# A change to a kernel

A Trainium2 kernel in raw Bass. Each change is traced through the code before it is run; then its result is given, and at the end why.

## The inputs

From the reference program:

~~~python
D_MODEL = 1024
BATCH = 1
SEQ = 1024
DEPTH = 1
DEC_BATCH = 8
DEC_SEQ = 1
PAST_LEN = 1024
PAGE_SIZE = 128
NSA_HEADS = 8
NSA_KV_HEADS = 2
NSA_GROUP = NSA_HEADS // NSA_KV_HEADS
HEAD_DIM = 64
CMP_BLOCK = 32
SEL_BLOCK = 64
TOP_N = 16
WINDOW = 512
N_KV_SLOTS = 4
QBLK = 64
SCALE = HEAD_DIM ** -0.5
NSA_WIDTH = NSA_HEADS * HEAD_DIM
KV_WIDTH = NSA_KV_HEADS * HEAD_DIM
HG_HEADS = 4
HG_DIM = 128
HG_WIDTH = HG_HEADS * HG_DIM
HG_CHUNK = 64
HG_SCALE = HG_DIM ** -0.5
REL_BUCKETS = 32
REL_MAX_DIST = 128
D_FF = 2816
CONV_W = 3
EPS = 1e-6
SPLITS = (NSA_WIDTH, 6 * KV_WIDTH, 3 * NSA_HEADS, HG_WIDTH, HG_WIDTH, HG_WIDTH, HG_WIDTH, 2 * D_MODEL)
SPLIT_IDX = tuple(int(v) for v in np.cumsum(SPLITS)[:-1])
C_IN = sum(SPLITS)
kernel_name = 'nsa_hgrn2_convffn_hybrid_step'
~~~

The reference program's inputs, by name, type and shape:

~~~text
x_prompt: float32 [1, 1024, 1024]
x_sample: float32 [8, 1, 1024]
cache_kv: float32 [1, 80, 128, 4, 2, 64]
page_table: int32 [8, 8]
state_kv_win: float32 [1, 8, 512, 2, 2, 64]
state_hgrn: float32 [1, 8, 4, 128, 128]
state_conv: float32 [1, 8, 2, 2816]
rel_table: float32 [32, 8]
hg_lb_logits: float32 [2, 512]
norm1_g: float32 [1, 1024]
w_in: float32 [1, 1024, 5400]
q_norm_g: float32 [1, 64]
k_norm_g: float32 [1, 3, 64]
phi_k_w1: float32 [1, 32, 64, 64]
phi_k_w2: float32 [1, 64, 64]
phi_v_w1: float32 [1, 32, 64, 64]
phi_v_w2: float32 [1, 64, 64]
hg_norm_g: float32 [1, 128]
w_nsa_out: float32 [1, 512, 1024]
w_hg_out: float32 [1, 512, 1024]
w_o: float32 [1, 1024, 1024]
norm2_g: float32 [1, 1024]
w_gate: float32 [1, 1024, 2816]
w_up: float32 [1, 1024, 2816]
conv_w: float32 [1, 3, 2816]
conv_b: float32 [1, 2816]
w_down: float32 [1, 2816, 1024]
~~~

## The kernel

This version passes the check below. Parts that the changes do not touch are left out, as marked.

~~~python
import concourse.bass as bass
from concourse import mybir
F32 = mybir.dt.float32
FR = mybir.dt.float32r
I32 = mybir.dt.int32
ALU = mybir.AluOpType
ACT = mybir.ActivationFunctionType
AX = mybir.AxisListType.X
P = 128
D = 1024
KD = D // P
SEQ = 1024
NS = 8
NT = SEQ + NS
TC = NT // 3
NTT = 9
HEADS, GROUPS, HD = 8, 2, 64
R = HEADS // GROUPS
HG = 512
# ... lines 20 to 25 left out
def rows(tt):
    return P if tt < 8 else NS
# ... lines 28 to 32 left out
        self.psum = nc.alloc_psum_tensor("psum", [P, 8, 512], F32)
# ... lines 34 to 36 left out
    def low(self, name, shape, dt=F32):
        size = 4
        for s in shape[1:]:
            size *= s
        size = (size + 31) // 32 * 32
        assert self.base + size <= self.top, (name, self.base + size - self.top)
        t = self.nc.alloc_sbuf_tensor_at(name, list(shape), dt, offset=self.base)
        self.base += size
        return t
# ... lines 46 to 53 left out
    def sem(self, name):
        self.n += 1
        s = self.nc.alloc_semaphore(f"{name}_{self.n}")
        self.open.append(s)
        return s
# ... lines 59 to 62 left out
def load_and_norm(c, io, tables, early):
# ... lines 64 to 75 left out
    sq, mv, iv, rt, scaled, raw_t, norm_t, raw_a, raw_v, hi, lo = (
# ... lines 77 to 81 left out
    with nc.Block() as block:
# ... lines 83 to 103 left out
        def _(act):
# ... lines 105 to 117 left out
            for tt in range(NTT):
# ... lines 119 to 126 left out
                act.activation(xt[:, tt % 3, 0:4, 0:n], four(raw_bank(tt, 0), n), ACT.Copy).then_inc(raw_a, 1)
# ... lines 128 to 133 left out
        def _(dve):
            dve.memset(c.ones[:, :], 1.0)
            def split(tt):
                n = rows(tt)
                for half in range(2):
                    dve.wait_ge(hi, 2 * tt + half + 1)
                    out = c.xl[:, 4 * half:4 * half + 4, tt * P:tt * P + n]
                    dve.tensor_tensor(out, four(norm_bank(tt, half), n),
                                      c.xh[:, 4 * half:4 * half + 4, tt * P:tt * P + n].bitcast(F32), ALU.subtract).then_inc(lo, 1)
            for tt in range(NTT):
                n = rows(tt)
                dve.wait_ge(sq, tt + 1)
# ... lines 146 to 165 left out
        def _(pe):
            pe.wait_ge(id_in, 16)
            def turn_raw(tt):
                n = rows(tt)
                pe.wait_ge(x_in[tt % 3], 16 * (tt // 3 + 1))
                for half in range(2):
                    if tt >= 2:
                        pe.wait_ge(raw_v if half else raw_a, tt - 1)
# ... lines 174 to 178 left out
            def turn_norm(tt):
                n = rows(tt)
                pe.wait_ge(scaled, tt + 1)
                for half in range(2):
                    if tt >= 2:
                        pe.wait_ge(lo, 2 * (tt - 2) + half + 1)
# ... lines 185 to 195 left out
            pe.wait_ge(raw_a, NTT)
            pe.wait_ge(raw_v, NTT)
            pe.wait_ge(lo, 2 * NTT)
            pe.transpose(c.psum[:, 4, 0:113], ctr[0:113, :], c.ident[0:113, 0:113]).then_inc(ct_t, 1)
# ... lines 200 to 205 left out
        mm = pe.matmul(out, wl, xh, start=False, stop=(last and k == n - 1))
# ... lines 207 to 211 left out
def finish(c, io, x_at, o_at):
# ... lines 213 to 233 left out
    sq = c.low("t_sq", [P, NT])
# ... lines 235 to 283 left out
    with nc.Block() as block:
# ... lines 285 to 337 left out
        def _(act):
            act.preload_act_table(ACT.Sigmoid)
            def high(u):
# ... lines 341 to 346 left out
                act.activation(wh[:, b, :, :], raw[:, b, :, :], ACT.Copy).then_inc(hi, 1)
            def y_high(u):
# ... lines 349 to 351 left out
                act.activation(wyh[:, u % 2, :, :], wy[:, u % 2, :, :], ACT.Copy).then_inc(y_hi, 1)
            def mixed_high(g, k):
                act.activation(oh[g][:, k, :], o_in[g][:, k, :], ACT.Copy).then_inc(o_hi, 1)
            def merged_high(ch):
                for t in range(3):
                    n = 3 * ch + t
                    act.wait_ge(merged, n + 1)
                    act.activation(mh[:, ch, cols(t)], sg[:, (3 * (KD + ch) + t) % 4, :], ACT.Copy).then_inc(m_hi, 1)
# ... lines 360 to 381 left out
            for w in range(NO):
                high(U0 + w + 1)
                act.wait_ge(bank_free[w % 2], w // 2 + 2)
                if w == 0:
                    act.activation(acc[:, :], x2[:, 0, :], ACT.Square).then_inc(squared, 1)
                else:
                    if w >= 2:
                        act.wait_ge(summed, w - 1)
                    act.activation(sq[:, :], x2[:, w, :], ACT.Square).then_inc(squared, 1)
                act.activation(gh[:, w, :], x2[:, w, :], ACT.Copy, scale=c.ct[:, 8 + w:9 + w]).then_inc(g_hi, 1)
            def high_in_loop(u, b, half):
                act.wait_ge(w_in[b], half * 16 + 16)
                act.wait_ge(prod[b], half + (1 - BASE))
                act.activation(wh[:, b, :, :], raw[:, b, :, :], ACT.Copy).then_inc(hi, 1)
            def tile(g, i, first):
                h0 = units[g] // 2
# ... lines 398 to 404 left out
                act.wait_ge(bank_free[0], i + (h0 + (2 - BASE)))
                act.activation(tail[:, bass.ds(i + t0, 1), :].rearrange("p a t -> p (a t)"), gate[:, SEQ:2 + NT],
                               ACT.Copy).then_inc(tail_d, 1)
# ... lines 408 to 412 left out
                act.activation(hh[:, bass.ds(i, 1), :].rearrange("p a t -> p (a t)"), hid[:, :], ACT.Copy).then_inc(hh_done, 1)
# ... lines 414 to 431 left out
        def _(dve):
# ... lines 433 to 438 left out
            def low(u, b):
                dve.wait_ge(hi, u + 1)
                dve.tensor_tensor(wl[:, b, :, :], raw[:, b, :, :], wh[:, b, :, :].bitcast(F32), ALU.subtract).then_inc(raw_free, 1)
# ... lines 442 to 479 left out
            for w in range(NO):
# ... lines 481 to 485 left out
                if w:
# ... lines 487 to 489 left out
                    dve.tensor_tensor(acc[:, :], acc[:, :], sq[:, :], ALU.add).then_inc(summed, 1)
# ... lines 491 to 499 left out
            def tile(g, i, first):
                h0 = units[g] // 2
# ... lines 502 to 508 left out
                dve.wait_ge(prod[0], i + (h0 + (2 - BASE)))
# ... lines 510 to 515 left out
                dve.wait_ge(bank_free[0], i + (h0 + (2 - BASE)))
# ... lines 517 to 519 left out
                dve.tensor_scalar(act_c[:, 0:SEQ], gate[:, 0:SEQ], col(W0), col(CB), ALU.mult, ALU.add).then_inc(cv, 1)
                dve.tensor_scalar(act_c[:, SEQ:NT], srow[:, 0, :], col(W0), col(CB), ALU.mult, ALU.add).then_inc(cv, 1)
# ... lines 522 to 536 left out
                dve.wait_ge(prod[1], i + (h0 + (2 - BASE)))
# ... lines 538 to 566 left out
        def _(pe):
# ... lines 568 to 621 left out
            def product(u, b, half, first=False):
                pe.wait_ge(raw_free, u + 3)
                pe.wait_ge(bank_free[b], half + (1 - BASE))
# ... lines 625 to 628 left out
            def down(u, b, half, g, n):
                pe.wait_ge(raw_free, u + 3)
                pe.wait_ge(bank_free[b], half + (1 - BASE))
# ... lines 632 to 637 left out
            for g, n in enumerate(FF_GROUPS):
                h0 = units[g] // 2
# ... lines 640 to 652 left out
def store_y(c, io, tail, r_at):
# ... lines 654 to 658 left out
    with nc.Block() as block:
        @block.tensor
        def _(pe):
            for tt in range(NTT):
                n = rows(tt)
                for half in range(2):
                    u = 2 * tt + half
                    if u >= 8:
                        pe.wait_ge(ev_v if half else ev_a, (u - 8) // 2 + 1)
# ... lines 668 to 676 left out
        def _(act):
            for tt in range(NTT):
# ... lines 679 to 682 left out
                act.activation(ys[0:n, tt % 3, 0:512], c.psum[0:n, (2 * tt) % 8, :], ACT.Copy).then_inc(ev_a, 1)
# ... lines 684 to 707 left out
def project_tokens(c, io, tag, tiles, act_tile, dve_tile, pe_tile, pool_tile, act_end, pe_end, pool_end, raw=None, w_in=None, sp_end=None):
# ... lines 709 to 720 left out
    with nc.Block() as block:
# ... lines 722 to 748 left out
        def _(act):
            def high(j):
                w = sum(x for _, x in tiles[j])
                for k in range(KD):
# ... lines 753 to 756 left out
                    act.activation(wh[:, k, 0:w], raw[:, q % 3, 0:w], ACT.Copy).then_inc(hi, 1)
# ... lines 758 to 766 left out
            def low(j):
                w = sum(x for _, x in tiles[j])
                for k in range(KD):
                    q = j * KD + k
                    dve.wait_ge(hi, q + 1)
                    dve.tensor_tensor(wl[:, k, 0:w], raw[:, q % 3, 0:w], wh[:, k, 0:w].bitcast(F32), ALU.subtract).then_inc(lo, 1)
# ... lines 773 to 801 left out
    after, c.base = c.base, spare
# ... lines 803 to 810 left out
def project_nsa(c, io, tables, spare, raw, w_in):
    after, c.base = c.base, spare
    c.low("raw_n_at", [P, 3, 512])
    sq = c.low("nsq", [P, 2, 512])
# ... lines 815 to 829 left out
    def act_values(act, n, tt, z):
# ... lines 831 to 833 left out
        act.activation(wk[0:m, n % 3, :], z, ACT.Copy).then_inc(cpy, 1)
        if n == NSTEP:
            evac(act, n - 1)
    def act_tile(act, n, j, tt, z):
# ... lines 838 to 843 left out
        act.activation(sq[0:m, n % 2, 0:b - a], z[:, a:b], ACT.Square).then_inc(sqd, 1)
        if j:
# ... lines 846 to 849 left out
            act.activation(wk[0:m, n % 3, 0:w], z[:, 0:w], ACT.Copy).then_inc(cpy, 1)
            if j == 1:
                act.activation(c.v_sel[0:m, tt, :], z[:, 384:512], ACT.Copy).then_inc(vcp, 1)
            else:
                act.activation(c.v_win[0:m, tt, :], z[:, 128:256], ACT.Copy).then_inc(vcp, 1)
                act.activation(c.gates[0:m, tt, :], z[:, 256:280], ACT.Copy).then_inc(vcp, 1)
# ... lines 856 to 859 left out
    def evac(act, n):
        j, tt = divmod(n, NTT)
# ... lines 862 to 865 left out
        if j == 0:
            act.activation(c.qt[:, :, tok], b[:, :, 0:m], ACT.Copy, scale=c.qg[:, 1:2]).then_inc(ev, 1)
        elif j == 1:
            if tt < 8:
                act.activation(c.kvct[:, :, tok], b[:, 0:2, 0:m], ACT.Copy)
            act.activation(c.kselt[:, tok], b[:, 2, 0:m], ACT.Copy).then_inc(ev, 1)
        else:
            act.activation(c.kwint[:, tok], b[:, 0, 0:m], ACT.Copy).then_inc(ev, 1)
    def dve_tile(dve, n, j, tt, z, z_free):
        if j == 3:
            dve.wait_ge(cpy, n - NTT + 1)
# ... lines 877 to 888 left out
        dve.tensor_reduce(s[:, 0, :], sq[0:m, n % 2, 0:b - a].rearrange("p (h d) -> p h d", h=h), AX, ALU.add).then_inc(red, 1)
# ... lines 890 to 905 left out
        else:
            dve.wait_ge(cpy, n - NTT + 1)
            o = wk[0:m, n % 3, a:b].rearrange("p (g d) -> p g d", g=GROUPS)
            dve.wait_ge(vcp, (n - NTT + 1) if j == 1 else 9 + 2 * (n - 2 * NTT + 1))
            dve.tensor_tensor(o, z[:, a:b].rearrange("p (g d) -> p g d", g=GROUPS),
                              s[:, 3, :].unsqueeze(2).to_broadcast([m, GROUPS, HD]), ALU.mult).then_inc(z_free, 1)
            dve.wait_ge(z_free, n + 1)
            dve.tensor_tensor(o, o, kg[0:m, j - 1, :].unsqueeze(1).to_broadcast([m, GROUPS, HD]), ALU.mult).then_inc(ready, 1)
    def transposes(pe, n):
        j, tt = divmod(n, NTT)
        m = rows(tt)
# ... lines 917 to 920 left out
        for i in cols:
            mm = pe.transpose(c.psum[:, 3 + n % 2, i * P:i * P + m], wk[0:m, n % 3, i * P:(i + 1) * P], c.ident[0:m, 0:m])
# ... lines 923 to 928 left out
    def pool_tile(pool, n, j, tt):
        m = rows(tt)
# ... lines 931 to 939 left out
        if j == 1:
            pool.wait_ge(ready, n + 1)
            pool.wait_ge(cpy, n - NTT + 1)
# ... lines 943 to 948 left out
        if j == 3:
            pool.wait_ge(cpy, n - NTT + 1)
            pool.dma_start(c.hv_dram[tt * P:tt * P + m, :], wk[0:m, n % 3, :]).then_inc(out[n % 3], 16)
# ... lines 952 to 968 left out
def pair_masks(np):
    s, t = np.arange(P)[:, None] % 32, np.arange(32)[None, :]
    fine, coarse = np.zeros((P, 4, 32), np.float32), np.zeros((P, 2, 16), np.float32)
    fine[:, 0, :] = s == t
    level = lambda m: (s // (2 * m) == t // (2 * m)) & (s % (2 * m) < m) & (t % (2 * m) >= m)
    for l, m in enumerate((1, 2, 4)):
        fine[:, 1 + l, :] = level(m)
    coarse[:, 0, :] = level(8)[:, [x for x in range(32) if x % 16 >= 8]]
    coarse[:, 1, :] = level(16)[:, 16:32]
    return fine, coarse
def recurrent_mixer(c, io):
    nc = c.nc
    low0 = c.base
    NH, NCH = 4, SEQ // P
# ... lines 983 to 989 stand in the diff
    at = c.low("r_at", [P, NCH, P])
    pm = c.low("r_pm", [P, 4, 256])
    pc = c.low("r_pc", [P, 2, NCH, 16])
    y = c.low("r_y", [P, 256])
    kd = c.low("r_kd", [P, NCH, P])
    S_ = c.low("r_states", [P, NCH, P])
    sq = c.low("r_sq", [P, SEQ])
    orow = c.low("r_o", [P, SEQ])
# ... lines 998 to 1014 stand in the diff
    hi, lo, p_done, p_free, f_raw, f_done, q_done, k_done = (
        c.sem("r_" + x) for x in ("hi", "lo", "p_done", "p_free", "f_raw", "f_done", "q_done", "k_done"))
    wq, wk, tot, level_done, fine_done, y_done, coarse_done, at_done = (
        c.sem("r_" + x) for x in ("wq", "wk", "tot", "level", "fine_m", "y", "coarse_m", "at"))
    k_turned, kd_done, upd, state, val, o_out, squared, summed, logged, root, normed = (
        c.sem("r_" + x) for x in ("k_turned", "kd", "upd", "state", "val", "o_out", "squared", "summed", "logged", "root", "normed"))
# ... lines 1021 to 1026 stand in the diff
    ob = c.psum[:, O:O + 2, :].rearrange("p b x -> p (b x)")
    tiles = [(kind, h) for h in range(NH) for kind in ("f", "q")] + [("g", h) for h in range(NH)]
    columns = {"f": C_HF, "q": C_HQ, "g": C_HGATE}
    w_v = io["w_in"][0].rearrange("(k p) n -> p k n", p=P)
    halves = lambda x, m: x[:, 0:SEQ].rearrange("p (b two m) -> p b two m", two=2, m=m)
    cols = lambda t: slice(t * TC, (t + 1) * TC)
# ... lines 1033 to 1036 left out
    with nc.Block() as block:
        @block.sync
        def _(sp):
            def load(u):
                kind, h = tiles[u]
                at0 = columns[kind] + h * P
                if u >= 2:
                    sp.wait_ge(lo, u - 1)
                sp.dma_start(raw[:, u % 2, :, :], w_v[:, :, at0:at0 + P]).then_inc(w_in[u % 2], 16)
            load(0)
# ... lines 1047 to 1055 stand in the diff
                if u in (6, 8, 10):
                    h = (u - 6) // 2
                    sp.wait_ge(state, NCH * (h + 1))
                    sp.dma_start(out_v[h], S_[:, NCH - 1, :]).then_inc(so, 16)
            sp.wait_ge(val, 3)
            for h in range(3):
                sp.dma_start(ss[h].rearrange("p (s v) -> p s v", s=NS), st_v[h]).then_inc(ss_in, 16)
            sp.wait_ge(state, NCH * NH)
            sp.dma_start(out_v[3], S_[:, NCH - 1, :]).then_inc(so, 16)
            for h in range(NH):
                sp.wait_ge(new_state, NS * (h + 1))
                sp.dma_start(so_v[h], ss[h].rearrange("p (s v) -> p s v", s=NS)).then_inc(es_out, 16)
            sp.wait_ge(so, 16 * NH)
            sp.wait_ge(es_out, 16 * NH)
        @block.tensor
        def _(pe):
            def level(h, i):
# ... lines 1073 to 1084 left out
                for ch in range(NCH):
                    b = ch * P
                    if i < 4:
                        for g in range(4):
                            x = slice(b + 32 * g, b + 32 * g + 32)
                            mm = pe.matmul(c.psum[32 * g:32 * g + 32, X + i // 2, 256 * (i % 2) + 32 * ch:256 * (i % 2) + 32 * ch + 32],
                                           K[:, x], Q[:, x], start=True, stop=True)
                    elif i < 6:
                        for g in range(4):
                            x = slice(b + 32 * g, b + 32 * g + 32)
                            to = Q[:, x].rearrange("p (a two m) -> p a two m", two=2, m=8)[:, :, 1, :] if i == 4 else Q[:, b + 32 * g + 16:b + 32 * g + 32]
                            o0 = 128 * (i - 4) + 16 * ch
                            mm = pe.matmul(c.psum[32 * g:32 * g + 32, X + 2, o0:o0 + 16], K[:, x], to, start=True, stop=True)
                    elif i == 6:
                        for g in (0, 2):
                            x = b + 32 * g
                            mm = pe.matmul(c.psum[32 * g:32 * g + 32, X + 2, 256 + 32 * ch:288 + 32 * ch], K[:, x:x + 32], Q[:, x + 32:x + 64],
                                           start=True, stop=True)
                    else:
                        mm = pe.matmul(c.psum[0:64, X + 3, 64 * ch:64 * ch + 64], K[:, b:b + 64], Q[:, b + 64:b + 128], start=True, stop=True)
                mm.then_inc(level_done, 1)
            def turn_keys(h):
                pe.wait_ge(wk, 7 * (h + 1))
                if h:
                    pe.wait_ge(logged, h)
                for ch in range(NCH):
                    mm = pe.transpose(ob[:, ch * P:(ch + 1) * P], k[:, h % 2, ch * P:(ch + 1) * P], c.ident[:, :])
                mm.then_inc(k_turned, 1)
# ... lines 1113 to 1119 stand in the diff
            def values(h):
                pe.wait_ge(at_done, 7 * (h + 1))
                pe.wait_ge(state, NCH * (h + 1))
                for ch in range(NCH):
                    o = ob[:, ch * P:(ch + 1) * P]
# ... lines 1125 to 1128 left out
            def norm_sums(h):
                pe.wait_ge(squared, h + 1)
                pe.wait_ge(o_out, h + 1)
                for b in range(2):
                    mm = pe.matmul(c.psum[:, O + b, :], c.ones[:, :], sq[:, b * 512:(b + 1) * 512], start=True, stop=True)
                mm.then_inc(summed, 1)
# ... lines 1135 to 1162 stand in the diff
            def slot(j):
                if 0 <= j < 12 * NH:
                    h, i = divmod(j, 12)
                    if i < 8:
                        level(h, i)
                    if i == 8:
                        turn_keys(h)
                    if i == 9:
                        update(h)
                    if i == 11:
                        values(h)
                if j in norm_slot:
# ... lines 1175 to 1185 stand in the diff
                u, t = divmod(n, 3)
                if half == 0:
                    if t == 0:
                        pe.wait_ge(lo, u + 1)
                    if n >= 2:
                        pe.wait_ge(p_free, n - 1)
                mm = three_pass(pe, c.psum[:, n % 2, 0:TC],
                                [(wh[:, u % 2, x, :], wl[:, u % 2, x, :], c.xh[:, x, cols(t)], c.xl[:, x, cols(t)])
                                 for x in range(4 * half, 4 * half + 4)], first=(half == 0), last=(half == 1))
                if half:
# ... lines 1196 to 1198 left out
        def _(act):
# ... lines 1200 to 1202 left out
            def high(u):
# ... lines 1204 to 1206 left out
                act.activation(wh[:, u % 2, :, :], raw[:, u % 2, :, :], ACT.Copy).then_inc(hi, 1)
            def evac(n):
# ... lines 1209 to 1212 left out
                if kind == "f":
                    if t == 0 and h >= 2:
                        act.wait_ge(state, NCH * (h - 1))
# ... lines 1216 to 1219 left out
                elif kind == "q":
                    if t == 0 and h >= 2:
                        act.wait_ge(val, h - 1)
                    if t == 2:
                        act.activation(q8[:, h, :], z[:, TC - NS:TC], ACT.Copy, scale=float(P) ** -0.5).then_inc(small, 1)
                    act.activation(q[:, h % 2, cols(t)], z, ACT.Copy, scale=float(P) ** -0.5).then_inc(q_done, 1)
# ... lines 1226 to 1232 left out
            def to_at(h, dst, src):
                act.activation(dst, src, ACT.Copy).then_inc(at_done, 1)
            def slot(j):
                if 0 <= j < 12 * NH:
                    h, i = divmod(j, 12)
                    if i == 8:
# ... lines 1239 to 1241 left out
                        for b in range(2):
                            act.activation(kd[:, 4 * b:4 * b + 4, :].rearrange("p c x -> p (c x)"), c.psum[:, O + b, :], ACT.Copy).then_inc(kd_done, 1)
                    if i == 9:
# ... lines 1245 to 1249 left out
                        for g in (0, 2):
                            g0 = 32 * g
                            to_at(h, at[g0:g0 + 32, :, g0 + 32:g0 + 64],
                                  c.psum[g0:g0 + 32, X + 2, 256:512].rearrange("p (c t) -> p c t", c=NCH))
                        act.wait_ge(level_done, 8 * h + 8)
                        to_at(h, at[0:64, :, 64:128], c.psum[0:64, X + 3, :].rearrange("p (c t) -> p c t", c=NCH))
                        act.wait_ge(y_done, 3 * (h + 1))
                        for g in range(4):
                            g0 = 32 * g
                            to_at(h, at[g0:g0 + 32, :, g0:g0 + 32], y[g0:g0 + 32, :].rearrange("p (c t) -> p c t", c=NCH))
                    if i == 11:
# ... lines 1261 to 1263 left out
                        act.activation(sq[:, :], orow[:, :], ACT.Square).then_inc(squared, 1)
# ... lines 1265 to 1267 left out
                    if h:
                        act.wait_ge(normed, h)
                    act.activation(rs[:, :], ob, ACT.Ln, bias=eps[:, 0:1], scale=1.0 / P).then_inc(logged, 1)
                    act.wait_ge(logged, h + 1)
                    act.activation(rs[:, :], rs[:, :], ACT.Exp, scale=-0.5).then_inc(root, 1)
# ... lines 1273 to 1283 stand in the diff
                if hb % 2:
                    evac(hb // 2)
                if hb % 6 == 2 and 2 <= hb // 6 + 1 < len(tiles):
                    high(hb // 6 + 1)
                slot(hb - 12)
            act.wait_ge(sum8, 1)
            act.activation(r8[:, :], c.psum[:, O + 1, 0:NH * NS], ACT.Ln, bias=eps[:, 0:1], scale=1.0 / P).then_inc(log8, 1)
            act.wait_ge(log8, 1)
# ... lines 1292 to 1305 stand in the diff
                if i >= 2:
                    pool.wait_ge(tot, 7 * h + i - 1)
                    pool.wait_ge(wk, 7 * h + i - 1)
                x, T = halves(k[:, h % 2, :], m), halves(f[:, h % 2, :], m)
                nb = SEQ // (2 * m)
                x, T = x[:, :, 0, :], T[:, :, 1, 0:1]
                pool.tensor_tensor(x, x, T.to_broadcast([P, nb, m]), ALU.mult).then_inc(wk, 1)
            def gate(n):
                m = n - 24
                h, t = divmod(m, 3)
                pool.wait_ge(g_prod, m + 1)
                if t == 0:
                    pool.wait_ge(normed, h + 1)
                w = TC if t < 2 else TC - NS
                if t == 2:
# ... lines 1321 to 1336 stand in the diff
                    gate(n)
                if hb % 12 == 6 and hb < 48:
                    keys(hb // 12)
# ... lines 1340 to 1347 stand in the diff
            lg = c.ct[:, 104:112].rearrange("p (r h) -> p r h", r=2)
            dve.tensor_tensor(lbt[:, 2, :], lg[:, 0, :], lg[:, 1, :], ALU.max).then_inc(lb_v, 1)
            dve.wait_ge(lb_v, 1)
            for r in range(2):
                dve.tensor_tensor(lbt[:, r, :], lg[:, r, :], lbt[:, 2, :], ALU.subtract).then_inc(lb_v, 1)
# ... lines 1353 to 1360 left out
            def low(u):
                dve.wait_ge(hi, u + 1)
                dve.tensor_tensor(wl[:, u % 2, :, :], raw[:, u % 2, :, :], wh[:, u % 2, :, :].bitcast(F32), ALU.subtract).then_inc(lo, 1)
            def forget(n):
                u, t = divmod(n, 3)
                kind, h = tiles[u]
                if kind == "f":
# ... lines 1368 to 1372 left out
                    if t == 2:
                        dve.wait_ge(f_done, 3 * (h + 1))
                        dve.tensor_scalar(f8[:, h, :], f[:, h % 2, SEQ:NT], 1.0, None, ALU.mult).then_inc(small, 1)
# ... lines 1376 to 1381 left out
            def step(h, i):
                dve.wait_ge(level_done, 8 * h + i + 1)
                Q, F = q[:, h % 2, :], f[:, h % 2, :]
                if i == 0:
                    dve.tensor_tensor(Q[:, 0:SEQ], Q[:, 0:SEQ], F[:, 0:SEQ], ALU.mult).then_inc(wq, 1)
                    return
                m = 1 << (i - 1)
                nb = SEQ // (2 * m)
# ... lines 1390 to 1393 left out
                dve.tensor_tensor(x, x, T[:, :, 0, 0:1].to_broadcast([P, nb, m]), ALU.mult).then_inc(wq, 1)
                dve.wait_ge(wq, 8 * h + i + 1)
                dve.tensor_tensor(T[:, :, 0, 0:1], T[:, :, 0, 0:1], T[:, :, 1, 0:1], ALU.mult).then_inc(tot, 1)
            def near(h):
                dve.wait_ge(level_done, 8 * h + 4)
                if h == 0:
                    dve.wait_ge(m_in, 32)
                dve.tensor_tensor(pm[:, :, :].rearrange("p l (c t) -> p l c t", c=NCH),
                                  xb(slice(0, 1024)).rearrange("p (l c t) -> p l c t", l=4, c=NCH),
                                  fine[:, :, :].unsqueeze(2).to_broadcast([P, 4, NCH, 32]), ALU.mult).then_inc(fine_done, 1)
            def near_sum(h):
# ... lines 1405 to 1407 left out
                dve.tensor_reduce(y[:, :], pm[:, :, :].rearrange("p l x -> p x l"), AX, ALU.add).then_inc(y_done, 1)
            def middle(h):
                dve.wait_ge(level_done, 8 * h + 7)
                dve.tensor_tensor(pc[:, :, :, :], xb(slice(1024, 1280)).rearrange("p (l c t) -> p l c t", l=2, c=NCH),
                                  coarse[:, :, :].unsqueeze(2).to_broadcast([P, 2, NCH, 16]), ALU.mult).then_inc(coarse_done, 1)
                dve.wait_ge(coarse_done, h + 1)
                dve.wait_ge(y_done, 3 * h + 1)
                to = y[:, :].rearrange("p (ca two m) -> p ca two m", two=2, m=8)[:, :, 1, :]
                dve.tensor_tensor(to, to, pc[:, 0, :, :].rearrange("p c (a m) -> p (c a) m", m=8), ALU.add).then_inc(y_done, 1)
                dve.wait_ge(y_done, 3 * h + 2)
                to = y[:, :].rearrange("p (c t) -> p c t", c=NCH)[:, :, 16:32]
                dve.tensor_tensor(to, to, pc[:, 1, :, :], ALU.add).then_inc(y_done, 1)
            def chain(h):
# ... lines 1421 to 1426 left out
                for ch in range(1, NCH):
                    dve.wait_ge(state, NCH * h + ch)
                    dve.scalar_tensor_tensor(out=S_[:, ch, :], in0=S_[:, ch - 1, :], scalar=f[:, h % 2, ch * P:ch * P + 1],
                                             in1=ob[:, ch * P:(ch + 1) * P], op0=ALU.mult, op1=ALU.add).then_inc(state, 1)
            def slot(j):
                if 0 <= j < 12 * NH:
# ... lines 1433 to 1446 left out
                if j - 3 in norm_slot:
# ... lines 1448 to 1450 left out
                    dve.scalar_tensor_tensor(out=c.o_hg[:, h, 0:SEQ], in0=orow[:, :], scalar=gn, in1=rs[:, :],
                                             op0=ALU.mult, op1=ALU.mult).then_inc(normed, 1)
                if 47 <= j < 51:
                    h = j - 47
                    dve.wait_ge(outer, h + 1)
                    if h == 0:
                        dve.wait_ge(ss_in, 16 * NH)
                        dve.wait_ge(small, 3 * NH)
                    for s in range(NS):
                        x = ss[h][:, s * P:(s + 1) * P]
# ... lines 1461 to 1466 stand in the diff
                if hb % 2:
                    forget(hb // 2)
                if hb % 6 == 3 and 2 <= hb // 6 + 1 < len(tiles):
                    low(hb // 6 + 1)
                slot(hb - 12)
            dve.wait_ge(root8, 1)
            dve.wait_ge(o8_done, 2)
            dve.scalar_tensor_tensor(out=o8[:, :], in0=o8[:, :], scalar=gn, in1=r8[:, :], op0=ALU.mult, op1=ALU.mult).then_inc(n8, 1)
            dve.wait_ge(n8, 1)
            dve.wait_ge(g8_done, NH)
            dve.tensor_tensor(c.o_hg[:, :, SEQ:NT], o8[:, :].rearrange("p (h s) -> p h s", h=NH), g8[:, :, :], ALU.mult)
# ... lines 1478 to 1485 left out
def position_constants(np):
# ... lines 1487 to 1493 left out
    one = np.concatenate([onehot(toe), onehot(cmpd), onehot(512 - np.arange(512)), onehot(np.array([0])),
                          onehot(SEQ - 31 - 32 * np.arange(32))], axis=1)
# ... lines 1496 to 1511 left out
class PositionTables:
    def __init__(self, c, io):
# ... lines 1514 to 1518 left out
        self.S = {x: c.sem("pt_" + x) for x in ("small", "mm", "v", "w", "all", "wts")}
    def weights(self, pool):
        c, io = self.c, self.io
        for kv, nm in enumerate(("k", "v")):
            for g in range(2):
                lo = slice(g * HD, (g + 1) * HD)
                pool.dma_start(c.w1[lo, kv, :, :], io[f"phi_{nm}_w1"][0].rearrange("j d e -> d j e")).then_inc(self.S["wts"], 16)
                pool.dma_start(c.w2[lo, kv, lo], io[f"phi_{nm}_w2"][0]).then_inc(self.S["wts"], 16)
    def pool(self, pool):
        c, io, S = self.c, self.io, self.S
        pool.dma_start(self.rel[:, :], io["rel_table"]).then_inc(S["small"], 16)
        pool.dma_start(self.one[:, :], io["c_one"][:, 0:ONE_C + 1024]).then_inc(S["small"], 16)
        pool.dma_start(self.cmask[:, :], io["c_masks"][:, 0:392]).then_inc(S["small"], 16)
        for g in range(2):
            lo, other = slice(g * HD, (g + 1) * HD), slice((1 - g) * HD, (2 - g) * HD)
            pool.memset(c.w2[lo, :, other], 0.0)
    def pool_later(self, pool):
        c, io, S = self.c, self.io, self.S
# ... lines 1537 to 1544 left out
        pool.dma_start(c.strip_dram, self.strip[:, :].unsqueeze(1).to_broadcast([HEADS, P, 384])).then_inc(S["w"], 16)
    def tensor(self, pe):
        c, S = self.c, self.S
        pe.wait_ge(S["small"], 48)
# ... lines 1549 to 1553 left out
        c, S = self.c, self.S
# ... lines 1555 to 1576 left out
class Compress:
    def __init__(self, c, tag, nb, src, ckt, cv, bank):
        self.c, self.nb, self.src, self.ckt, self.cv, self.bank = c, nb, src, ckt, cv, bank
        self.h = c.low("cmh" + tag, [P, 2, nb])
        self.sq = c.low("cmsq" + tag, [P, nb])
        self.t = c.low("cmt" + tag, [P, 3, nb])
        self.S = {x: c.sem("cm_" + x + tag) for x in ("p1", "h", "p2", "sq", "p3", "mv", "iv", "rt", "ck", "cv", "ckc")}
    def pe_first(self, pe, n, part=0, parts=1):
        S, nb = self.S, self.nb
# ... lines 1586 to 1597 left out
        S, nb, b2 = self.S, self.nb, self.bank + 1
# ... lines 1599 to 1606 left out
    def pe_third(self, pe, n):
        S, nb = self.S, self.nb
        pe.wait_ge(S["sq"], n + 1)
        pe.matmul(self.c.psum[:, self.bank + 1, 5 * nb:6 * nb], self.c.halves[:, :], self.sq[:, :], start=True, stop=True).then_inc(S["p3"], 1)
    def act_first(self, act, n):
        S, nb = self.S, self.nb
        act.wait_ge(S["p1"], n + 1)
        act.activation(self.h[:, :, :].rearrange("p a n -> p (a n)"), self.c.psum[:, self.bank, 0:2 * nb], ACT.Gelu_apprx_tanh).then_inc(S["h"], 1)
    def act_second(self, act, n):
        S, nb, b2 = self.S, self.nb, self.bank + 1
# ... lines 1617 to 1620 left out
        act.activation(self.cv(n), self.c.psum[0:32, b2, nb:5 * nb].rearrange("p (s x) -> p s x", x=P), ACT.Copy).then_inc(S["cv"], 1)
        act.wait_ge(S["cv"], n + 1)
        act.activation(self.sq[:, :], self.t[:, 2, :], ACT.Square).then_inc(S["sq"], 1)
    def act_third(self, act, n):
        S = self.S
# ... lines 1626 to 1628 left out
        S, nb = self.S, self.nb
# ... lines 1630 to 1636 left out
def attend_prompt(c, io):
# ... lines 1638 to 1669 left out
    ss = c.low("s_sel", [P, 2, 2, SEQ])
# ... lines 1671 to 1681 left out
    S = {x: c.sem("a_" + x) for x in ("init", "qk", "red", "ex", "tp", "ev_a", "ev_v", "pv", "rc", "gt", "om", "oa")}
# ... lines 1683 to 1728 left out
    with nc.Block() as block:
# ... lines 1730 to 1883 left out
        def _(act):
# ... lines 1885 to 1893 left out
            def evac(u, i):
# ... lines 1895 to 1897 left out
                if gr[0][0] == "r":
                    if u >= 2:
                        act.wait_ge(S["om"], u - 1)
                    act.activation(rsb[:, u % 2, :], c.psum[:, TB + G % 2, 0:3 * P], ACT.Copy).then_inc(S["ev_a"], 1)
# ... lines 1902 to 1905 left out
                act.activation(pt[0:m, G % 3, 0:len(gr) * P], c.psum[0:m, TB + G % 2, 0:len(gr) * P], ACT.Copy).then_inc(S["ev_a"], 1)
# ... lines 1907 to 1938 left out
def attend_samples(c, io):
# ... lines 1940 to 1942 left out
    NB = NS * 32
# ... lines 1944 to 1957 left out
    sq = nc.alloc_sbuf_tensor_at("s_sq", [P, NB], F32, offset=kwin_at + 12 * NB)
    S = {x: c.sem("d_" + x) for x in ("pg2", "w1v", "tp", "ea", "ev", "wt", "we", "sc", "p1", "h", "p2", "copied", "sq", "p3", "mv", "iv",
# ... lines 1960 to 1971 left out
    with nc.Block() as block:
# ... lines 1973 to 1986 left out
        def _(act):
            def evac(s):
# ... lines 1989 to 1991 left out
                act.activation(kst[:, s % 2, 0:512], c.psum[:, TB, :], ACT.Copy).then_inc(S["ea"], 1)
# ... lines 1993 to 2006 left out
            act.activation(t[:, 2, :], c.psum[:, 0, 0:NB], ACT.Copy).then_inc(S["copied"], 1)
            act.wait_ge(S["copied"], 1)
            act.activation(sq[:, :], t[:, 2, :], ACT.Square).then_inc(S["sq"], 1)
# ... lines 2010 to 2030 left out
        def _(pe):
# ... lines 2032 to 2057 left out
            def compress(first, last):
                for x in range(first, last):
# ... lines 2060 to 2063 left out
                    for n in range(4):
                        r32 = slice(32 * n, 32 * n + 32)
# ... lines 2066 to 2087 left out
            pe.wait_ge(S["sq"], 1)
            pe.matmul(c.psum[:, 3, 0:NB], c.halves[:, :], sq[:, :], start=True, stop=True).then_inc(S["p3"], 1)
# ... lines 2090 to 2108 left out
    with nc.Block() as block:
# ... lines 2110 to 2160 left out
        def _(dve):
# ... lines 2162 to 2200 left out
            dve.tensor_scalar(nw_[:, 0, :], c.dec[:, P + 24:P + 32], p_s[:, SEQ:SEQ + 1], None, ALU.mult).then_inc(T["ready"], 1)
# ... lines 2202 to 2207 left out
        def _(act):
# ... lines 2209 to 2214 left out
            for b in range(2):
                act.activation(pts[:, 4 * b:4 * b + 4, :].rearrange("p a n -> p (a n)"), c.psum[:, b, :], ACT.Copy).then_inc(T["ta"], 1)
            act.wait_ge(T["o"], 1)
            act.activation(osb[:, :, :].rearrange("p a x -> p (a x)"), c.psum[:, 3, 0:256], ACT.Copy).then_inc(T["oe"], 1)
# ... lines 2219 to 2225 left out
def program(nc, io):
    c = Core(nc)
    c.xt_dram = nc.dram_tensor("xt_copy", (P, KD * NT), F32, kind="Internal").ap()
    c.ident = c.low("ident", [P, P])
# ... lines 2230 to 2256 left out
    c.hv_dram = nc.dram_tensor("hv_copy", (NT, HG), F32, kind="Internal").ap()
# ... lines 2258 to 2300 left out
def constants():
    import numpy as np
    fine, coarse = pair_masks(np)
# ... lines 2304 to 2322 left out
~~~

## The check

Each version is built for the chip and then run in the instruction-level simulator with its race detector on. The run must end, and the outputs must be finite and agree with the reference within bounds. A version can fail by a data race, a semaphore race, a deadlock, NaN or inf, wrong values, a read of memory that it has not written, or a refusal by the build. The simulator fills memory that was never written with NaN and refuses most reads of bytes that still belong to an earlier tile.

## Change 1, to the kernel above

~~~diff
--- before.py
+++ after.py
@@ -983,7 +983,8 @@
     q = c.low("r_q", [P, 2, NT])
     f = c.low("r_f", [P, 2, NT])
     k = c.low("r_k", [P, 2, NT])
-    v = c.low("r_v", [P, NTT, HG])
+    v = c.low("r_v", [P, NCH, HG])
+    v8 = c.low("r_v8", [P, P])
     raw = c.low("r_raw", [P, 2, KD, P])
     wh = c.low("r_wh", [P, 2, KD, P], FR)
     wl = c.low("r_wl", [P, 2, KD, P], FR)
@@ -998,17 +999,17 @@
     rs = c.low("r_rs", [P, SEQ])
     sg = c.low("r_sg", [P, 2, TC])
     ss3 = c.low("r_ss3", [P, SEQ])
-    vma = c.low("r_vm", [NS, SEQ])
+    vm = c.low("r_vm", [P, SEQ])
     fine = c.low("r_fine", [P, 4, 32])
     coarse = c.low("r_coarse", [P, 2, 16])
-    f8, k8c, q8, g8 = (c.low("r_" + x, [P, NH, NS]) for x in ("f8", "k8c", "q8", "g8"))
-    k8 = kd[0:NS, 0:4, :].rearrange("p c x -> p (c x)")
+    f8, q8, g8 = (c.low("r_" + x, [P, NH, NS]) for x in ("f8", "q8", "g8"))
+    k8c = c.low("r_k8c", [P, NH, 32])
+    k8 = kd[:, 0, :]
     o8, s8, r8 = (c.low("r_" + x, [P, NH * NS]) for x in ("o8", "s8", "r8"))
     lbt = c.low("r_lbt", [P, 5, NH])
     eps = c.low("r_eps", [P, 1])
     lb, oml, gn = lbt[:, 3, :], lbt[:, 4, :], c.ct[:, 112:113]
     ss = [f[:, 0, 0:SEQ], k[:, 0, 0:SEQ], q[:, 0, 0:SEQ], ss3[:, :]]
-    vm = [vma[:, :], pm[0:NS, :, :].rearrange("p l x -> p (l x)")]
     w_in = [c.sem(f"r_w_in{i}") for i in range(2)]
     v_in, m_in, so, es_out, ss_in = (c.sem("r_" + x) for x in ("v_in", "m_in", "so", "es_out", "ss_in"))
     lb_v, lb_e, zeroed = c.sem("r_lb_v"), c.sem("r_lb_e"), c.sem("r_zeroed")
@@ -1021,6 +1022,7 @@
     g_sig, g_prod, g_mul, g8_done = (c.sem("r_" + x) for x in ("g_sig", "g_prod", "g_mul", "g8"))
     small, k8_t, k8_done, vm_done, outer, new_state, read, o8_done, sum8, log8, root8, n8 = (
         c.sem("r8_" + x) for x in ("small", "k8_t", "k8", "vm", "outer", "state", "read", "o8", "sum", "log", "root", "n"))
+    cleared, v8_in, read_a, read_v, read_t = (c.sem("r8_" + x) for x in ("cleared", "v8_in", "read_a", "read_v", "read_t"))
     HB = 72
     X, O = 2, 6
     xb = lambda n: c.psum[:, X:X + 4, :].rearrange("p b x -> p (b x)")[:, n]
@@ -1047,9 +1049,11 @@
             load(1)
             sp.dma_start(fine[:, :, :], io["c_fine"]).then_inc(m_in, 16)
             sp.dma_start(coarse[:, :, :], io["c_coarse"]).then_inc(m_in, 16)
-            for tt in range(NTT):
-                n = rows(tt)
-                sp.dma_start(v[0:n, tt, :], c.hv_dram[tt * P:tt * P + n, :]).then_inc(v_in, 16)
+            for tt in range(NCH):
+                sp.dma_start(v[:, tt, :], c.hv_dram[tt * P:(tt + 1) * P, :]).then_inc(v_in, 16)
+            sp.wait_ge(cleared, 2)
+            for h in range(NH):
+                sp.dma_start(v8[32 * h:32 * h + NS, :], c.hv_dram[SEQ:NT, h * P:(h + 1) * P]).then_inc(v8_in, 16)
             sp.dma_start(ss[3].rearrange("p (s v) -> p s v", s=NS), st_v[3]).then_inc(ss_in, 16)
             for u in range(2, len(tiles)):
                 load(u)
@@ -1113,7 +1117,7 @@
             def update(h):
                 pe.wait_ge(kd_done, 2 * (h + 1))
                 if h == 0:
-                    pe.wait_ge(v_in, 16 * NTT)
+                    pe.wait_ge(v_in, 16 * NCH)
                 for ch in range(NCH):
                     mm = pe.matmul(ob[:, ch * P:(ch + 1) * P], kd[:, ch, :], v[:, ch, h * P:(h + 1) * P], start=True, stop=True)
                 mm.then_inc(upd, 1)
@@ -1135,28 +1139,38 @@
             def sample_keys():
                 pe.wait_ge(small, 3 * NH)
                 pe.wait_ge(fine_done, NH)
-                for h in range(NH):
-                    mm = pe.transpose(c.psum[0:NS, X, h * P:(h + 1) * P], k8c[:, h, :], c.ident[:, :])
-                mm.then_inc(k8_t, 1)
-            def sample_outer(h):
-                pe.wait_ge(k8_done, 1)
-                pe.wait_ge(vm_done, h + 1)
-                if h == 0:
+                pe.transpose(c.psum[:, X, 0:P], k8c[:, :, :].rearrange("p h s -> p (h s)"), c.ident[:, :]).then_inc(k8_t, 1)
+            def sample_outer(h0):
+                if h0 == 0:
+                    pe.wait_ge(k8_done, 1)
+                    pe.wait_ge(vm_done, 1)
                     pe.wait_ge(at_done, 7 * NH)
                     pe.wait_ge(coarse_done, NH)
-                if h >= 2:
-                    pe.wait_ge(new_state, NS * (h - 1))
+                else:
+                    pe.wait_ge(new_state, NS * h0)
                 for j in range(2):
-                    mm = pe.matmul(c.psum[:, X + 2 * ((h + 1) % 2) + j, :], k8[:, h * P:(h + 1) * P], vm[h % 2][:, j * 512:(j + 1) * 512],
-                                   start=True, stop=True)
-                mm.then_inc(outer, 1)
-            def sample_read(h):
-                pe.wait_ge(new_state, NS * (h + 1))
-                if h == 0:
+                    for h in (h0, h0 + 1):
+                        r32 = slice(32 * h, 32 * h + 32)
+                        mm = pe.matmul(c.psum[:, X + 2 * ((h + 1) % 2) + j, :], k8[r32, :], vm[r32, j * 512:(j + 1) * 512],
+                                       start=True, stop=True)
+                        if j:
+                            mm.then_inc(outer, 1)
+            def sample_read(h0):
+                pe.wait_ge(new_state, NS * (h0 + 2))
+                if h0 == 0:
                     pe.wait_ge(logged, NH)
-                for s in range(NS):
-                    mm = pe.matmul(c.psum[:, O, h * NS + s:h * NS + s + 1], ss[h][:, s * P:(s + 1) * P], q8[:, h, s:s + 1], start=True, stop=True)
+                for h in (h0, h0 + 1):
+                    for s in range(NS):
+                        g0 = 32 * (s % 4)
+                        at0 = (2 * (h % 2) + s // 4) * P
+                        mm = pe.matmul(c.psum[g0:g0 + 32, O + h0 // 2, at0:at0 + P], q8[:, h, s:s + 1].to_broadcast([P, 32]),
+                                       ss[h][:, s * P:(s + 1) * P], start=True, stop=True)
                 mm.then_inc(read, 1)
+            def turn_read(half):
+                pe.wait_ge(read_v if half else read_a, 1)
+                for x in range(4):
+                    mm = pe.transpose(c.psum[:, X + half, x * P:(x + 1) * P], sq[:, half * 512 + x * P:half * 512 + (x + 1) * P], c.ident[:, :])
+                mm.then_inc(read_t, 1)
             def sample_sums():
                 pe.wait_ge(o8_done, 2)
                 pe.matmul(c.psum[:, O + 1, 0:NH * NS], c.ones[:, :], s8[:, :], start=True, stop=True).then_inc(sum8, 1)
@@ -1175,11 +1189,13 @@
                     norm_sums(norm_slot.index(j))
                 if j == 46:
                     sample_keys()
-                if 47 <= j < 51:
-                    sample_outer(j - 47)
-                if 51 <= j < 55:
-                    sample_read(j - 51)
-                if j == 56:
+                if j in (47, 50):
+                    sample_outer(0 if j == 47 else 2)
+                if j in (51, 54):
+                    sample_read(0 if j == 51 else 2)
+                if j in (52, 55):
+                    turn_read(0 if j == 52 else 1)
+                if j == 57:
                     sample_sums()
             for hb in range(HB):
                 n, half = divmod(hb, 2)
@@ -1273,11 +1289,16 @@
                 if j == 46:
                     act.wait_ge(k8_t, 1)
                     act.wait_ge(upd, NH)
-                    act.activation(k8, c.psum[0:NS, X, :], ACT.Copy).then_inc(k8_done, 1)
+                    act.activation(k8, c.psum[:, X, 0:P], ACT.Copy).then_inc(k8_done, 1)
+                if j == 51:
+                    act.wait_ge(read, 1)
+                    act.activation(sq[:, 0:512], c.psum[:, O, :], ACT.Copy).then_inc(read_a, 1)
                 if j == 55:
-                    act.wait_ge(read, NH)
-                    act.activation(o8[:, :], c.psum[:, O, 0:NH * NS], ACT.Copy).then_inc(o8_done, 1)
-                    act.activation(s8[:, :], c.psum[:, O, 0:NH * NS], ACT.Square).then_inc(o8_done, 1)
+                    act.wait_ge(read_t, 2)
+                    turned = c.psum[:, X:X + 2, :].rearrange("p b (x j r) -> p (b x) j r", x=4, j=4)[:, :, :, 0]
+                    eight = lambda x: x[:, :].rearrange("p (x j) -> p x j", j=4)
+                    act.activation(eight(o8), turned, ACT.Copy).then_inc(o8_done, 1)
+                    act.activation(eight(s8), turned, ACT.Square).then_inc(o8_done, 1)
             high(0)
             high(1)
             for hb in range(HB):
@@ -1292,14 +1313,17 @@
             act.activation(r8[:, :], r8[:, :], ACT.Exp, scale=-0.5).then_inc(root8, 1)
         @block.gpsimd
         def _(pool):
+            pool.memset(v8[:, :], 0.0).then_inc(cleared, 1)
+            pool.memset(k8c[:, :, :], 0.0).then_inc(cleared, 1)
             pool.memset(at[:, :, :], 0.0).then_inc(zeroed, 1)
+            pool.wait_ge(cleared, 2)
             def keys(h):
                 pool.wait_ge(f_done, 3 * (h + 1))
                 if h >= 2:
                     pool.wait_ge(k_turned, h - 1)
                 pool.tensor_scalar(k[:, h % 2, :], f[:, h % 2, :], -1.0, 1.0, ALU.mult, ALU.add).then_inc(k_done, 1)
                 pool.wait_ge(k_done, h + 1)
-                pool.tensor_scalar(k8c[:, h, :], k[:, h % 2, SEQ:NT], 1.0, None, ALU.mult).then_inc(small, 1)
+                pool.tensor_scalar(k8c[:, h, 0:NS], k[:, h % 2, SEQ:NT], 1.0, None, ALU.mult).then_inc(small, 1)
             def step(h, i):
                 m = 1 << (i - 1)
                 pool.wait_ge(level_done, 8 * h + i + 1)
@@ -1321,16 +1345,11 @@
                     pool.tensor_scalar(g8[:, h, :], sg[:, m % 2, w:TC], 1.0, None, ALU.mult).then_inc(g8_done, 1)
                 o = c.o_hg[:, h, t * TC:t * TC + w]
                 pool.tensor_tensor(o, o, sg[:, m % 2, 0:w], ALU.mult).then_inc(g_mul, 1)
-            def masked_values(h):
-                if h == 0:
-                    pool.wait_ge(v_in, 16 * NTT)
-                if h == 1:
-                    pool.wait_ge(y_done, 3 * NH)
-                if h >= 2:
-                    pool.wait_ge(outer, h - 1)
-                pool.tensor_tensor(vm[h % 2].rearrange("p (s x) -> p s x", s=NS),
-                                   v[0:NS, 8, h * P:(h + 1) * P].unsqueeze(1).to_broadcast([NS, NS, P]),
-                                   c.ident[0:NS, 0:NS].unsqueeze(2).to_broadcast([NS, NS, P]), ALU.mult).then_inc(vm_done, 1)
+            def masked_values():
+                pool.wait_ge(v8_in, 16 * NH)
+                pool.wait_ge(m_in, 32)
+                pool.tensor_tensor(vm[:, :].rearrange("p (s x) -> p s x", s=NS), v8[:, :].unsqueeze(1).to_broadcast([P, NS, P]),
+                                   fine[:, 0, 0:NS].unsqueeze(2).to_broadcast([P, NS, P]), ALU.mult).then_inc(vm_done, 1)
             for hb in range(HB):
                 n = hb // 2
                 if hb % 2 and n >= 24:
@@ -1340,8 +1359,8 @@
                 j = hb - 12
                 if 0 <= j < 12 * NH and 1 <= j % 12 < 8:
                     step(j // 12, j % 12)
-                if 44 <= j < 48:
-                    masked_values(j - 44)
+                if j == 10:
+                    masked_values()
         @block.vector
         def _(dve):
             dve.memset(eps[:, :], EPS)
@@ -1461,6 +1480,9 @@
                         dve.scalar_tensor_tensor(out=x, in0=x, scalar=f8[:, h, s:s + 1],
                                                  in1=xb(slice(1024 * ((h + 1) % 2) + s * P, 1024 * ((h + 1) % 2) + (s + 1) * P)),
                                                  op0=ALU.mult, op1=ALU.add).then_inc(new_state, 1)
+                if j == 54:
+                    dve.wait_ge(read, 2)
+                    dve.tensor_copy(sq[:, 512:1024], c.psum[:, O + 1, :]).then_inc(read_v, 1)
             low(0)
             low(1)
             for hb in range(HB):
~~~

### Trace

1. Hunks in order.
 - `v` becomes [P,8,512]; new `v8` [P,P].
 - `vma` and the `vm` list become `vm` [P,1024]; `k8c` becomes [P,4,32]; `k8` becomes `kd[:, 0, :]`.
 - Semaphores `cleared, v8_in, read_a, read_v, read_t` are added.
 - SP loads `v` in 8 DMAs, waits `cleared`, then loads four `v8` strips.
 - `update` waits 16*NCH.
 - PE: one key transpose; outer products in pairs over 32-row strips; reads with q8 stationary into banks O, O+1; `turn_read`; slots 47, 50, 51, 54, 52, 55, 57.
 - ACT: `k8` copy, copy of bank O at 51, strided copies at 55.
 - Pool: two memsets, `masked_values` once at j=10.
 - DVE: copy of bank O+1 at 54.

2. Space per partition. `v` falls from 9*512*4=18432 to 16384 (-2048); `v8` +512; `vm` unchanged at 4096; `k8c` 128 to 512 (+384). Net -1152 bytes. Space closes.

3. Who writes `v8`? Pool memsets all of it, then `k8c`, each incrementing `cleared`; SP waits 2, then writes rows 32h..32h+7. Pool reads after `v8_in` 64, four DMAs of 16, all required. Rows 8..31 of each strip are zeros. The memset's order before Pool's read is covered by `pool.wait_ge(cleared, 2)`. Two increments from one engine toward a wait for the total form no ambiguous wait. `k8c[:, h, 0:NS]` writes follow that wait. Columns 8..31 stay zero, and `small` still counts 3 per head.

4. Does SP's wait on `cleared` stall a cycle? The memsets are Pool's first instructions and wait on nothing; SP's earlier waits are none for loads 0 and 1. It closes.

5. `v_in`: the printed uses are `update` (128) and formerly `masked_values`. SP issues 8 DMAs, giving 128. All eight semaphores' counts match.

6. `masked_values` at j=10 waits `m_in` 32 (fine, coarse) and `v8_in`. `fine[:, 0, t]` is `s % 32 == t`, so row 32h+s of `vm` holds v only in block s. Shapes: [P,8,128] throughout. The old version shared `pm`; now `vm` has its own bytes. One write, `vm_done` reaches 1, and PE waits 1. Later Pool code does not write `vm`.

7. `sample_keys` at slot 46 (h=3, i=10). `k8c` flattened is [P,128] over h,s with strides 32,1, contiguous. The transpose writes all 128 rows of bank X, cols 0:128, with row 32h+s equal to key s of head h. Bank X was read by `near`, guarded by `fine_done` NH. `k8` is `kd[:, 0, :]`, written by ACT after `upd` NH, so the last update has read `kd`. At j=46 ACT waits k8_t; PE issues its slot 46 without waiting on ACT there. It closes.

8. `sample_outer(0)` at 47: waits k8_done 1, vm_done 1, at_done 28, coarse_done 4. Is bank X, X+1 safe? Head h uses X+2*((h+1)%2)+j: h=0 gives X+2, X+3 and h=1 gives X, X+1. Bank X was read by ACT's k8 copy, done by k8_done; X and X+1 by `near` through `fine_done` in the same queue; X+2, X+3 by ACT `to_at` and DVE `middle`, covered. Operands: `k8[r32]` [32,128] and `vm[r32, 512]` both start at 32h, so K=32 and row group h. Base 96 for h=3 is a legal quadrant.

9. Are row tiles 0 and 1 ever in one bank together? Order is j=0: h0 in X+2, h1 in X; j=1: h0 in X+3, h1 in X+1. Different row tiles go to different banks, so the PSUM page of the Trainium skill, which forbids different row tiles in one bank at once, is met. The pair 2,3 starts after `new_state` 16, when DVE has read everything, and those reads follow the first pair's completion. `outer` rises by two per call on j=1 in head order; matmuls complete in program order by the tensor engine page, so `outer >= h+1` covers both halves of head h.

10. DVE at j=47..50 processes heads 0..3, waiting `outer` h+1. Heads 0 and 1 need PE slot 47 only; heads 2 and 3 need PE slot 50. PE slot 50 waits new_state 16 from DVE j=47,48. PE slots 48 and 49 hold only norm and product work. Product's `p_free` waits at hb 60 to 62 concern evacuation of g tiles; does DVE feed those? Gate waits `normed` h+1, from DVE at `j - 3 in norm_slot`; those for early heads sit ahead. `norm_slot` is in omitted lines, and its timing is unaltered. DVE's former wait for `outer` 3 at j=49 depended on PE slot 49; it now depends on slot 50.

11. Possible cycle: DVE at hb=61 (j=49) waits `outer` 3 from PE slot 50, hb=62. PE between needs hb 61 and 62 products: n=30 and 31, requiring p_free up to 30, that is tile n=29 evacuated. Gate n=24 is m=0, h=0; n=27..29 are h=1 and n=30..32 h=2. Pool's gate for h=1 needs normed 2, presumably produced long before. For h=2, n=30, needs normed 3: head 2's slot near its own 12-slot span plus a few. Where `p_free` for g tiles comes from lies in omitted lines, but `g_prod` in Pool's gate suggests another engine evacuates. Head 3's `normed` 4 comes late: head 3 values at slot 47, so norm_slot[3] is at least about 48 and DVE's normed at about 51 or later. n=33 gate needs it; by then DVE has passed 50. No closed loop is visible.

12. `ob` use at the end: norm_sums for head 3 writes O,O+1; ACT Ln read gives `logged` 4. `sample_read(0)` at 51 waits new_state 16 and logged 4, then writes bank O only. ACT's `logged` increments twice per head? Printed: Ln increments `logged`, Exp increments `root`; so 4 is all heads. If norm_slot[3] on PE exceeds 51, `logged` 4 could never come first; the old `sample_read(0)` at 51 carried the same wait in the same slot, and the new one adds none there beyond new_state 16.

13. ACT's new slot 51 waits `read` 1, which needs PE slot 51, which needs logged 4. The Ln block's offset is on an unseen line, but it precedes this new `if` textually, so an offset of at most slot 51 suffices. PE's old slot 51 could tolerate Ln later; here an Ln at ACT j=52 or beyond would close a cycle. DVE `normed` is at `j - 3 in norm_slot`, and Ln sits between; values(3) being at 47, ACT's Square at 47 gives `squared`, and norm_sums soon after with Ln by 51 is the natural fit. Nothing printed contradicts it.

14. Overwrite of `sq`: ACT writes sq[:,0:512] after `read` 1, itself after logged 4, thus after norm_sums 3 read `sq`. DVE writes sq[:,512:1024] after `read` 2. Bytes are disjoint.

15. `sample_read`: stationary q8 broadcast [P,32], moving ss [P,128]; output partitions g0..g0+31, columns at0..at0+127. Head 0: s=0..3 at block 0, s=4..7 at block 1; head 1: blocks 2, 3. Bank columns 0..511 exactly, all four quadrants written. Column tile positions match g0. start=True clears bits only, and nothing accumulates, so earlier blocks keep data. Row r in quadrant s%4 holds o over 128 v columns. K is all 128, one row tile. A zero-step stationary read keeps dim 0 as the partitions; the Trainium skill limits fast load steps to a range containing zero.

16. `turn_read(0)` at 52 waits read_a 1 and writes bank X. Are X, X+1 free? They held heads 1 and 3. Head 3's outer is read by DVE up to new_state 32, and `turn_read(0)` has seen only 16 through `sample_read(0)`. Does another wait cover it? PE `sample_outer(2)` at 50 wrote head 3 into X, X+1 and awaits nothing after. `read_a` comes from ACT after `read` 1. So PE could write bank X while DVE head 3 still reads it, unless ordered otherwise.

17. Test that order through `logged` 4: norm_sums(3) waits squared 4 and o_out 4, from ACT or DVE. Ln for head 3 waits `normed` 3, from DVE. Neither printed item follows DVE j=50's sample work. Head 3's `normed` (4) follows, but PE does not wait on it at 52. Product waits `p_free`: at hb 64, n=32, needs p_free 31, tile 30, head 2; its gate needs normed 3, not 4. So no printed edge places DVE's head 3 reads before PE's slot-52 transpose. DVE at j=50 needs outer 4, issued at slot 50; its eight operations follow head 2's eight, because head 2 also started only then. PE meanwhile does two product halves, sample_read(0), and ACT's copy.

18. Timing does not rescue it: even were DVE usually finished, the detector wants an edge. Written bytes at slot 52 are bank X, columns 0..511, exactly head 3's blocks s=0..3; DVE reads xb(0..511). The data being overwritten would also spoil ss[3]. `turn_read(1)` at 55 is behind `sample_read(2)` with new_state 32, so bank X+1 is ordered.

19. Remaining: at 55 `turned` picks r=0 of each 32, (x 8, j 4): x=2h+s/4, giving index 8h+s, matching `o8`. Sums at 57 wait o8_done 2 and write O+1, whose DVE reader finished through read_v. HB gives j up to 59, so every slot runs.

20. Forecast: values, shapes and space hold. The earliest and firmest fault is bank X at slot 52: transpose write against DVE's head 3 read, with only new_state 16 behind it. The hidden lines in `norm_slot` handling could add an edge, leaving some doubt; a data race is expected.

Verdict before the run: it fails with a data race (chance of passing: 20 in 100).

### Result

The version failed with a data race.

~~~text
PsumBankConflict: PSUM bank conflict (core 0): PE WRITE(psum) and the earlier DVE READ(psum) both use PSUM bank 2, partitions 0-31, and nothing orders them: the earlier instruction is DVE instruction #1166 and engine PE is only synchronized with DVE instructions through #1154.
Prior Instruction I-14533 : DVE TensorScalarPtr out=[dt.float32@r_ss3_11504_set+384:[[1024, 128], [1, 128]]] in=[dt.float32@r_ss3_11504_set+384:[[1024, 128], [1, 128]], dt.float32@r_f8_11508_set+27:[[32, 128], [1, 1]], dt.float32@psum_set+1408:[[4096, 128], [1, 128]]] op0=AluOpType.mult reverse0=False op1=AluOpType.add reverse1=False apply_transpose=False is_tensor_scalar_addr=False is_scalar_tensor_tensor=True is_tensor_tensor_scan=False negate_second_output=False  update:S[r8_state_178]++1
Current Instruction I-13532 :  PE Matmult wait:S[r8_read_a_187]>=1 out=[dt.float32@psum_set+1024:[[4096, 128], [1, 128]]] in=[dt.float32@ident_49_set:[[128, 128], [1, 128]], dt.float32@r_sq_11500_set:[[1024, 128], [1, 128]]] start_tensor_calc=True stop_tensor_calc=True is_transpose=True tile_size=(128, 128) tile_position=(0, 0) 
~~~

## Trying a fix

Steps 16 to 18 found this. `f8`+27 and `r_ss3`+384 are head 3, s=3, and psum+1408 is column 384 of bank 2. DVE #1154, twelve instructions before #1166, comes before all of head 2's eight updates; of `new_state` PE has only 16. `turn_read(0)` needs `new_state` 32.

~~~diff
--- before.py
+++ after.py
@@ -1168,4 +1168,5 @@
                 mm.then_inc(read, 1)
             def turn_read(half):
+                pe.wait_ge(new_state, NS * NH)
                 pe.wait_ge(read_v if half else read_a, 1)
                 for x in range(4):
~~~

A count of 32 on `new_state` puts all of head 3's DVE reads of banks X and X+1 before both halves of `turn_read`. The wait moves ahead one that `sample_read(2)` already makes at slot 54. DVE's updates at j=50 need `outer` 4 from PE slot 50, so no cycle shows. No space changes. The remaining risk is a later fault in the strided reads, the DVE copy at 54 or the values, which the stopped run never reached. Chance of passing: 85 in 100.

The patched version passed the check.

The run confirms that the missing order was PE's wait on DVE, and that the strided reads and the DVE copy at 54 pass; the patched version was not run on a chip. The patch cures the fault and keeps the change. It also holds `turn_read(0)` behind head 3's last four updates, which read bank X+1 and not bank X. "`turn_read(0)` needs `new_state` 32" is too high: bank X is free at 28. In `turn_read(1)` the wait adds nothing.

## Why change 1 failed

The deciding rule is in the code and the message: where two engines use the same PSUM bank and 32-partition quadrant, it may be rewritten only when waits (direct or through another engine), an explicit drain with its signal, or a barrier order the write after its last reader. Before the change the same DVE reads were safe because no printed PE write to bank X followed head 3's. By the PSUM page of the Trainium skill, a chip running the two together would raise `PSUM_COLLISION`, and an early transpose would overwrite the unread product.

The trace in hindsight. Step 16 decided it, by noting that `turn_read(0)` inherits only 16 of 32 updates; step 17 found no other printed edge, and step 18 named the bank and the bytes at risk. The reported pair shares the bank only: the first transpose writes columns 0 to 127 and the DVE reads columns 384 to 511, which the fourth transpose writes.

Step 5 is false in "All eight semaphores' counts match": there is one semaphore, `v_in`, raised by eight DMAs to 128.

Step 7 is false in "without waiting on ACT there": `sample_keys` waits `small` 12, and four of those increments are ACT's `q8` copies.

Steps 11 to 13 rested on left-out lines for `norm_slot` and the Ln block. The patched version keeps slots 50 and 51 and its run ended, so there is no deadlock there. The doubt about a hidden edge from `norm_slot` is settled by the message.

To carry over. When a change reuses a PSUM bank for a new later write, check that the wait it inherits covers the bank's last reader, here head 3's update for s=3, `new_state` 28, not just the heads whose data the new write carries.
